# A change to a kernel

A Trainium2 kernel in raw Bass. Each change is traced through the code before it is run; then its result is given, and at the end why.

## The inputs

From the reference program:

~~~python
D_MODEL = 1024
BATCH = 1
SEQ = 512
DEPTH = 1
HEAD_DIM = 64
FOX_HEADS = 8
NSA_HEADS = 8
NSA_KV_GROUPS = 2
NSA_REP = NSA_HEADS // NSA_KV_GROUPS
CMP_BLOCK = 32
CMP_STRIDE = 16
CMP_HIDDEN = 256
SLC_BLOCK = 64
SLC_TOPK = 16
WINDOW = 512
Q_BLOCK = 128
REL_BUCKETS = 32
REL_MAX_DIST = 128
D_FF = 4 * D_MODEL
RMS_EPS = 1e-6
NEG_INF = -1e30
FORCED_SCORE = 1e4
SCALE = HEAD_DIM ** -0.5
FOX_W = FOX_HEADS * HEAD_DIM
NSA_W = NSA_HEADS * HEAD_DIM
KV_W = NSA_KV_GROUPS * HEAD_DIM
IN_SPLITS = (FOX_W, FOX_W, FOX_W, FOX_HEADS,
             NSA_W, KV_W, KV_W, KV_W, KV_W, KV_W, KV_W, 3 * NSA_HEADS,
             D_MODEL, D_MODEL)
IN_WIDTH = sum(IN_SPLITS)
N_META = 16
BLOCK = 128
PAD = BLOCK - N_META
WINDOW_2 = 128
A_HEADS = 8
A_KV_HEADS = 2
A_HEAD_DIM = 64
B_HEADS = 8
B_HEAD_DIM = 64
B_Q_RANK = 256
B_KV_RANK = 128
IDX_HEADS = 4
IDX_DIM = 64
TOPK_MAX = 256
N_BUCKETS = 32
MAX_DISTANCE = 128
TOTAL_HEADS = A_HEADS + B_HEADS
EPS = 1e-6
NEG = -1e30
def setup_inputs(seed=0):
    out = dict(first_inputs(seed))
    for name, value in second_inputs(seed + 1).items():
        if name != "x":
            out[name + "_2"] = value
    return out
def setup_inputs(seed=0):
    import zlib
    import numpy as np
    out = dict(_drawn_inputs(seed))
    spreads = {}
    factors = {'cmp_pe_k': 4.62,
     'b_gates_2': 8.0,
     'q_norm_g_2': 8.0,
     'kv_norm_g_2': 4.542,
     'idx_k_ln_g_2': 4.916,
     'idx_k_ln_b_2': 8.0,
     'sinks_2': 29.869,
     'rel_bias_2': 2.739,
     'ffn_norm_g_2': 3.489}
    for name, (base, spread) in spreads.items():
        noise = np.random.default_rng([zlib.crc32(name.encode()), seed]).standard_normal(out[name].shape)
        drawn = base * np.exp(spread * noise) if base else spread * noise
        out[name] = jnp.asarray(drawn.astype(out[name].dtype))
    for name, factor in factors.items():
        out[name] = (out[name] * factor).astype(out[name].dtype)
    return out
~~~

## The kernel

This version passes the check below. Parts that the changes do not touch are left out, as marked.

~~~python
from contextlib import ExitStack
import numpy as np
import concourse.bass as bass
from concourse import mybir
F = mybir.dt.float32
R = mybir.dt.float32r
BF = mybir.dt.bfloat16
ALU = mybir.AluOpType
ACT = mybir.ActivationFunctionType
AX = mybir.AxisListType
T = 512
NM = 16
# ... lines 13 to 26 left out
def tile_list():
# ... lines 28 to 50 left out
    t += [("br2a", i, 1024, True) for i in range(4)]
    t += [("br2b", i, 1024, True) for i in range(4)]
# ... lines 53 to 62 left out
        self.sem, self.first, self.stop, n = sem, {}, {}, 0
# ... lines 64 to 67 left out
    def at(self, stage, i=0):
        return self.first[stage] + i + 1
    def end(self, stage):
        return self.stop[stage]
def build(nc, d, out):
    tiles = tile_list()
    tid = {(name, i): j for j, (name, i, n, split) in enumerate(tiles)}
    pool_lo = ("bkv", "bq", "ak", "aq", "uq", "uk", "uv", "ga2", "gb2")
    results = {"uq": 4, "uk": 9, "uv": 5, "br2a": 2, "br2b": 2}
# ... lines 77 to 91 left out
    with ExitStack() as ctx:
        def sb(name, shape, dt=F):
            return ctx.enter_context(nc.sbuf_tensor(name, shape, dt))
        def sem(name):
            return ctx.enter_context(nc.semaphore(name))
        with nc.sbuf_tensor("AHL", [128, 16 * T], F) as AHL:
            pass
        Ah, Al = sb("Ah", [128, 8, T], R), sb("Al", [128, 8, T], R)
        with nc.sbuf_tensor("BHF", [128, 8, T], F) as BHF:
            pass
        Bh, Bl = sb("Bh", [128, 8, T], R), sb("Bl", [128, 8, T], R)
        with nc.sbuf_tensor("WW", [128, 2048 * SPL], F) as WW:
# ... lines 104 to 107 left out
        with nc.sbuf_tensor("ARR", [128, 20288], R) as ARR, nc.sbuf_tensor("CTR", [128, 2 * T], R) as CTR:
# ... lines 109 to 203 left out
        E2 = {"A": [AHL[:, c:c + 257] for c in (2688, 2952, 5856, 6832, 7104, 7376, 7648, 7920)],
              "B": [X[:, c:c + n] for X, c, n in ((AR, 17824, 528), (AR, 18352, 528), (AHL, 3328, 400), (AHL, 3728, 400),
                                                  (AHL, 4128, 272), (AHL, 4400, 272), (AHL, 4672, 144), (AHL, 4816, 144))]}
        PT2 = {"A": [(AHL, 0), (AHL, 896), (AHL, 1792), (AHL, 4960)], "B": [(AHL, 0), (AR, 12992), (AHL, 1664), (AR, 14656)]}
        EMA, PTMA = ([BHF[:, 7, c + w * i:c + w * i + w] for i in range(2)] for c, w in ((384, 64), (128, 128)))
        EMB = [CTX[:, 256 * i:256 * i + 256].rearrange("p (a c) -> p a c", a=4) for i in range(2)]
        PTM = [AR[:, 18880:19392], AHL[:, 4960:5472]]
        SM2 = AR[:, 19904:20224]
        IQ, IK = v3(8192, 4, 512), AR[:, 5248:5776]
        NMX2, RSM2, RCP2, NSK = (SM2[:, 8 * i:8 * i + 8] for i in range(4))
# ... lines 214 to 219 left out
        rl = [E2["B"][0], E2["B"][1]]
        GO = [AR[:, c:c + 512] for c in (3168, 3680, 4224, 4736, 17152)]
        G2 = [AHL[:, 6144 + 512 * i:6656 + 512 * i] for i in range(4)] + [AR[:, 6336 + 512 * i:6848 + 512 * i] for i in range(4)]
# ... lines 223 to 253 left out
        n_rc, n_rd = sem("n_rc"), sem("n_rd")
        n_g, n_gp, n_xf = sem("n_g"), sem("n_gp"), sem("n_xf")
        n_xg, n_xr, n_xp, n_x = sem("n_xg"), sem("n_xr"), sem("n_xp"), sem("n_x")
        n_mp, n_ma, n_md = sem("n_mp"), Sig(sem("n_ma"), ("squares", 1), ("high", 1)), Sig(sem("n_md"), ("gains", 1), ("low", 1), ("var", 1))
        d_rbo, d_rbi = sem("d_rbo"), sem("d_rbi")
        chunks_of = {"nk": 1, "nq": 2}
        v_sq = Sig(sem("v_sq"), ("nk", 1), ("nq", 2))
        v_ps, v_bc = Sig(sem("v_ps"), ("nk", 1), ("nq", 1)), Sig(sem("v_bc"), ("nk", 1), ("nq", 1))
        v_v, v_r = Sig(sem("v_v"), ("nk", 2), ("nq", 2)), Sig(sem("v_r"), ("nk", 2), ("nq", 2))
        v_nr, v_g = Sig(sem("v_nr"), ("nk", 3), ("nq", 3)), Sig(sem("v_g"), ("nk", 1), ("nq", 2))
        e_a = Sig(sem("e_a"), ("fv", 2), ("ik", 6), ("vb", 4))
        e_d = Sig(sem("e_d"), ("fv", 2), ("a2", 8), ("kv0", 3), ("kv1", 3), ("ik", 5), ("bkv", 2),
                  ("ikt", 2), ("bq", 2))
        e_z = Sig(sem("e_z"), ("fq", 4), ("fk", 4), ("ks", 1), ("kw", 1), ("nq", 4), ("g1", 16), ("ak", 2), ("aq", 4))
        g_tr, g_ac, g_dv = sem("g_tr"), Sig(sem("g_ac"), ("ln", 2), ("cr", 2), ("th", 1)), Sig(sem("g_dv"), ("fx", 5), ("lf", 6), ("cl", 2), ("gt", 1))
        c_xp, c_th, c_hp, c_tr, c_ht, c_mm, c_ev = (sem("c_xp"), sem("c_th"), sem("c_hp"), sem("c_tr"), sem("c_ht"),
                                                  sem("c_mm"), sem("c_ev"))
        split_of = (("fq", 8, 8), ("fk", 16, 8), ("ks", 4, 4), ("kw", 4, 4), ("nq", 8, 8))
        s_hi = Sig(sem("s_hi"), *[(nm, a) for nm, a, b in split_of])
        s_lo = Sig(sem("s_lo"), *[(nm, b) for nm, a, b in split_of])
        p_sc, p_mx, p_ex, p_rc, p_nm = sem("p_sc"), sem("p_mx"), sem("p_ex"), sem("p_rc"), sem("p_nm")
        p_tr, p_cd, p_ca, p_pv = sem("p_tr"), sem("p_cd"), sem("p_ca"), sem("p_pv")
        p_hi, p_lo = sem("p_hi"), sem("p_lo")
        q_sc, q_dv, q_ex, q_nm, q_tr, q_cp, q_z = (sem("q_sc"), sem("q_dv"), sem("q_ex"), sem("q_nm"), sem("q_tr"),
                                                   sem("q_cp"), sem("q_z"))
        split2 = (("ak", 8, 8), ("aq", 8, 8), ("uq", 8, 8), ("km", 1, 2), ("kb", 8, 8))
# ... lines 280 to 286 stand in the diff
        g_ev = sem("g_ev")
        g_sc = Sig(sem("g_sc"), ("gates", 16), ("sums", 8))
        d_go, d_gi = [sem(f"d_go{i}") for i in range(5)], [sem(f"d_gi{i}") for i in range(4)]
        m_dv = Sig(sem("m_dv"), (1, 24), ("a", 8), ("b", 8))
        m_hi = Sig(sem("m_hi"), (1, 8), (2, 8))
        m_lo = Sig(sem("m_lo"), (1, 8), (2, 8))
        m_wo = Sig(sem("m_wo"), (1, 8), (2, 8))
        f_re, f_sq, f_hi, f_lo, f_ad = sem("f_re"), sem("f_sq"), sem("f_hi"), sem("f_lo"), sem("f_ad")
        u_z, u_zr, u_th, u_t2, u_t3 = sem("u_z"), sem("u_zr"), sem("u_th"), sem("u_t2"), sem("u_t3")
        u_hi, u_lo, u_ad = sem("u_hi"), sem("u_lo"), sem("u_ad")
        i_iq, i_qz = sem("i_iq"), sem("i_qz")
        i_bg, i_ln, i_lr, i_tr, i_sc, i_re, i_dv = (sem("i_bg"), sem("i_ln"), sem("i_lr"), sem("i_tr"), sem("i_sc"),
                                                  sem("i_re"), sem("i_dv"))
        k_top, k_msk = sem("k_top"), sem("k_msk")
        groups1 = [("f", p, 0) for p in range(4)] + [("n", p, br) for p in range(4) for br in (1, 2)]
        units1 = [(x, 2 * p + w, br, qt) for x, p, br in groups1 for qt in (3, 2, 1, 0) for w in range(2)]
        U1 = len(units1)
        D_T, D_V = 6, 8
        PIECES = {0: 0, 2: 1, 4: 2}
        D_E = D_V + 5
        SC1 = (0, 1, 2, 6)
        def pair_of(j):
            x, p, br = groups1[j]
            return None if br == 1 else p if x == "f" else 4 + p
        def values_no(j):
            return j + 1 + max(j - 4, 0) // 2
        def pair_end(pair):
            j = [pair_of(i) for i in range(len(groups1))].index(pair)
            return values_no(j) + (pair > 3)
# ... lines 316 to 329 left out
        def unit2(i):
            x, h, qt = "AB"[i // 32], 2 * (i // 8 % 4) + i % 2, 3 - i % 8 // 2
            meta = NM if x == "B" or qt == 0 else 0
            return x, h, qt, meta + (128 * qt + 128 if x == "B" else 256 if qt else 128), meta
        def scores2_at(i):
            x, h, qt, n, meta = unit2(i)
            if x == "A":
# ... lines 337 to 347 left out
        def blocks2(i):
            x, h, qt, n, meta = unit2(i)
            return (n - meta) // 128
        def turned2_at(j, w):
            return PT2["AB"[j // 4]][2 * (j % 2) + w]
        def turned2(i):
            x, h, qt, n, meta = unit2(i)
            X, c0 = turned2_at(i // 8, i % 2)
            if x == "A":
                c0 += 256 * qt - 128 if qt else 0
                return X[:, c0:c0 + n - meta].rearrange("p (a c) -> p a c", c=128)
            c0 += 128 * qt
            return X[:, c0:c0 + 384 * (qt + 1)].rearrange("p (a c) -> p a c", c=384)[:, :, 0:128]
        index_of = [(qt, h) for qt in (3, 2, 1, 0) for h in range(4)]
        top_seq, top_by = [], []
        for n in range(28):
            ready, left = [qt for qt in (3, 2, 1, 0) if n >= 4 * (4 - qt)], {}
            for m in range(5 if n < 16 else 128):
                left = {qt: 32 - sum(q == qt for q, c in top_seq) for qt in ready}
                qt = max(ready, key=lambda q: (left[q] * SCw[q], q), default=None)
                if qt is not None and left[qt]:
                    top_seq.append((qt, 32 - left[qt]))
            top_by.append(len(top_seq))
        def gate_tile(n):
            return tid["ga2" if n % 2 == 0 else "gb2", n // 2]
# ... lines 373 to 387 stand in the diff
            return 3 if t % 4 == 1 else 7
        def piece_no(t):
            return mm_no[tid["uv", 0]] - 14 + (t + 1) // 2
        MASK_AT = {20: 0, 21: 1, 22: 2, 23: 3}
        AQB, UQB = (5, 1, 7, 2), (5, 1, 6, 4)
        def sync_program(sp):
            def weights(j):
                if j >= RAW:
                    p = j - RAW
                    if tiles[p][3]:
                        sp.wait_ge(w_hi, hi_no[p])
                        sp.wait_ge(w_lop if tiles[p][0] in pool_lo else w_lo, lo_no[p])
                    else:
                        sp.wait_ge(w_mm, mm_no[p])
                n = tiles[j][2]
                sp.dma_start(WR[j % RAW][:, 0:n], d["w"][j, :, 0:n]).then_inc(w_ld[j % RAW], 16)
            sp.dma_start(CST[:, :], d["cst"]).then_inc(d_cst, 16)
            for k in range(4):
                sp.dma_start(x3[:, 2 * k:2 * k + 2, 0:T], d["xT"][:, 2 * k:2 * k + 2, :]).then_inc(d_x[k], 16)
                if k < 2:
                    weights(k)
            def gate_out(n):
                sp.wait_ge(g_ev, n + 1)
                sp.dma_start(d["gt"][n, :, :], GO[n % 4 if n < 15 else 4]).then_inc(d_go[n % 4 if n < 15 else 4], 16)
            def gate_in(q):
                n = gates2[q]
                if q < 4:
                    sp.wait_ge(r_tr, 32)
                elif q < 8:
                    sp.wait_ge(r_sc, 48)
                else:
                    sp.wait_ge(m_dv.sem, m_dv.at("a", q - 8))
# ... lines 420 to 425 left out
            in_at = {tid["br2b", 0]: (0, 1, 2, 3), tid["br2b", 3]: (4, 5, 6, 7), tid["wo2", 0]: (8, 9, 10), tid["wo2", 1]: (11,),
# ... lines 427 to 439 left out
        def tensor_program(pe):
# ... lines 441 to 447 left out
                def at(k):
                    pe.wait_ge(n_hi.sem, n_hi.at(nm, k))
                    pe.wait_ge(n_lo.sem, n_lo.at(nm, k))
# ... lines 451 to 477 left out
            def tokmajor(j, ks, n, base, ready=None, beside=None, meta=False):
                kx = 0
                for q, cnt in enumerate(ks):
                    wh, wl = halves_ready(j + q)
                    for kk in range(cnt):
# ... lines 483 to 487 left out
                        for a in range(5 if meta else 4):
# ... lines 489 to 526 left out
                feat2(tid[wo, 0], hM, [bank(0), bank(1)], ready)
                for i in range(2, 8):
                    pe.wait_ge(m_wo.sem, m_wo.at(ph, i - 2))
                    feat(tid[wo, i], hM, 8, bank(i % 2))
            def part(ws, c, kk, o, start, stop):
                a, b = ws[0][:, c:c + 128], ws[1][:, c:c + 128]
                mm(o, a, Bh[:, kk, :], start, False)
                mm(o, a, Bl[:, kk, :], False, False)
                return mm(o, b, Bh[:, kk, :], False, stop)
            def merge1():
                for i in range(8):
                    for w, nm in ((0, "ga"), (1, "gb")):
                        if i > 1:
                            pe.wait_ge(m_th.sem, m_th.at(1, 2 * (i - 2) + w))
                        feat(tid[nm, i], hA, 8, bank(w + 4 * (i % 2)))
                    if i == 0:
                        pe.wait_ge(p_lo, 8)
                    if i > 1:
                        pe.wait_ge(m_dv.sem, m_dv.at(1, 3 * (i - 2) + 1))
                    ws = halves_ready(tid["br", i])
                    for k in range(8):
                        last = part(ws, 128 * k, k, bank(2 + 4 * (i % 2) + k // 4), k % 4 == 0, k % 4 == 3)
                    last.then_inc(w_mm, 1)
                pe.wait_ge(m_th.sem, m_th.end(1))
                outputs(1, "wo")
            def sliding_part(o):
# ... lines 553 to 564 stand in the diff
            def sparse_part(o, ks):
# ... lines 566 to 575 stand in the diff
                    last = part(ws, 512 * (o % 2) + 128 * k, 4 + k, bank(B_BANK[o]), k == 0, k == 3)
                if 3 in ks:
                    last.then_inc(w_mm, 1)
            def merge2():
                for o in range(4):
                    sparse_part(o, (3,))
                for o in range(4, 8):
                    sparse_part(o, (0, 1, 2, 3))
                pe.wait_ge(m_dv.sem, m_dv.at("b", 2))
                outputs(2, "wo2")
            def scores1(i):
                x, h0, br, qt = units1[i]
                q0, n = 128 * qt, 128 * qt + 128
                o = [bank(SC1[(i + w) % 4])[:, 0:n] for w in range(2)]
                for w in range(2):
                    h, r = h0 + w, hrows(h0 + w)
                    if i + w > 3:
                        pe.wait_ge(p_mx, i + w - 3)
                    if x == "f":
                        mm(o[w], QF[h][r, q0:q0 + 128], KFL[h // 2][r, 0:n], True, False)
                    else:
                        kh, kl = (KSH, KSL) if br == 1 else (KWH, KWL)
                        mm(o[w], QN[h][:, q0:q0 + 128], kh[h // 4][:, 0:n], True, False)
                        mm(o[w], QN[h][:, q0:q0 + 128], kl[h // 4][:, 0:n], False, True).then_inc(p_sc, 1)
                if x == "f":
# ... lines 601 to 616 left out
            def values1(j, piece):
                x, p, br = groups1[j]
                pair = p + (4 if x == "n" else 0)
                if piece == 0:
                    copied1(8 * j + 1)
                    copied1(8 * j + 7)
                    if pair and br < 2:
                        pe.wait_ge(p_lo, pair)
# ... lines 625 to 632 left out
            def values_c(pair):
                g, r = pair // 2, slice(64 * (pair % 2), 64 * (pair % 2) + 64)
# ... lines 635 to 687 left out
            def scores2(i):
                x, h0, qt, n, meta = unit2(i)
                q0, o = 128 * qt, [scores2_at(i), scores2_at(i + 1)]
                q = [(QA if x == "A" else QB)[h0 + w][:, q0:q0 + 128] for w in range(2)]
                for w in range(2):
                    if i + w > 2:
                        pe.wait_ge(r_mx, scores2_free(i + w))
                    if x == "A":
                        g, k0 = (h0 + w) // 4, max(q0 - 128, 0)
                        if meta:
                            mm(o[w][:, 0:NM], q[w], KAM[g], True, False)
                            mm(o[w][:, 0:NM], q[w], KAML[g], False, True)
                        mm(o[w][:, meta:n], q[w], KA[g][:, k0:k0 + n - meta], True, False)
                        mm(o[w][:, meta:n], q[w], KAL[g][:, k0:k0 + n - meta], False, True).then_inc(r_sc, 1)
# ... lines 702 to 710 left out
                if x == "B":
                    for w in range(2):
# ... lines 713 to 716 left out
                        last.then_inc(r_sc, 1)
            def parts2(n):
                return [(0, NM), (NM, n)] if n > T else [(0, n)]
            def copied2(i):
                by_d, n = copy_no2(i)
                pe.wait_ge(r_cd if by_d else r_ca, n)
            def transposes2(i):
                x, h, qt, n, meta = unit2(i)
                pe.wait_ge(r_nm, i + 1)
                if i == 0:
                    pe.wait_ge(h_lo.sem, h_lo.end("uq"))
                if i > 1:
                    copied2(i - 2)
                if i % 8 == 1 and 1 < i < 34:
                    pe.wait_ge(r_mc, i // 8)
                if i % 8 == 7:
                    pair = i // 8
                    pe.wait_ge(r_em, 2 * pair + 2 if x == "A" else 8 * pair - 16)
                if i % 8 == 7 and x == "A":
                    pe.transpose(bank(5)[0:64, 128:256], EMA[pair % 2], ident).then_inc(r_mt, 1)
                for m in range(blocks2(i)):
                    c0 = meta + 128 * m
                    last = pe.transpose(bank(4 + i % 2)[:, 128 * m:128 * m + 128], E2[x][i % 8][:, c0:c0 + 128], ident)
                last.then_inc(r_tr, 1)
                if i % 8 == 7 and x == "B":
                    if pair == 4:
# ... lines 743 to 749 stand in the diff
            def values2(j, piece):
                x, p = "AB"[j // 4], j % 4
                if piece == 0:
                    copied2(8 * j + 1)
                    copied2(8 * j + 7)
                    if j:
                        pe.wait_ge(r_lo, j)
                for m in (((0,), (2,), (1, 3)) if x == "A" else ((0,), (1,), (2, 3)))[piece]:
                    for w in range(2):
                        h, (X, c0) = 2 * p + w, turned2_at(j, w)
                        o = bank(6)[hrows(h), :]
                        if x == "A":
                            n = 256 if m < 3 else 128
                            mm(o[:, 128 * m:128 * m + n], AV[:, m, 64 * (h // 4):64 * (h // 4) + 64],
                               X[:, c0 + 256 * m:c0 + 256 * m + n], m == 0, False)
                        else:
                            mm(o[:, 128 * m:T], VB[:, m, 64 * h:64 * h + 64], X[:, c0 + 512 * m:c0 + 512 + 384 * m], m == 0, False)
                if piece < 2:
                    return
                pe.wait_ge(r_mc, j + 1)
                if x == "A":
                    last = mm(bank(6)[:, 0:128], AVM[:, p // 2, :], PTMA[j % 2][0:64, :], False, True)
                else:
                    last = mm(bank(6), VBM[:, p, :], PTM[j % 2][0:64, :], False, True)
                last.then_inc(r_pv, 1)
            def projection(t):
                what, i = PROJ_AT[t]
# ... lines 777 to 779 left out
                elif PROJ_AT[t - 4][0] == "km":
                    pe.wait_ge(h_lo.sem, h_lo.end("km"))
                elif PROJ_AT[t - 4][0] == "kb":
                    pe.wait_ge(h_lo.sem, h_lo.at("kb", PROJ_AT[t - 4][1]))
                else:
                    pe.wait_ge(e_a.sem, e_a.at("vb", PROJ_AT[t - 4][1]))
# ... lines 786 to 799 left out
            def attention2():
                for t in range(U2 + D_E):
                    if t < U2 and t % 2 == 0:
                        scores2(t)
                    if t in PROJ_AT:
                        projection(t)
                    if t in A_AT:
                        sliding_part(A_AT[t])
# ... lines 808 to 996 left out
        def scalar_program(ac):
            split_at = [0]
            def split_to(J):
                while split_at[0] <= min(J, len(tiles) - 1):
                    j = split_at[0]
                    split_at[0] += 1
                    if not tiles[j][3]:
                        continue
                    n, p = tiles[j][2], (hi_no[j] - 1) % SPL
                    ac.wait_ge(w_ld[j % RAW], 16 * (j // RAW + 1))
                    if hi_no[j] > SPL:
                        ac.wait_ge(w_mm, mm_no[by_hi[hi_no[j] - SPL]])
                    ac.copy(WH[p][:, 0:n], WR[j % RAW][:, 0:n]).then_inc(w_hi, 1)
# ... lines 1010 to 1070 left out
            def high1(pair):
                ac.wait_ge(p_pv, pair_end(pair))
                ac.copy(Bh[:, pair, :], bank(5)).then_inc(p_hi, 1)
            def compressed(t):
                if t == C_EV:
                    ac.wait_ge(c_mm, 1)
                    ac.activation(KCH, bank(7)[:, 256:320], ACT.Copy, scale=0.5).then_inc(c_ev, 1)
                for qt in range(4):
                    if t == step_c(qt, 3):
                        ac.wait_ge(q_dv, 6 * qt + 3)
                        ac.activation(EC[qt], EC[qt], ACT.Exp).then_inc(q_ex, 1)
                    if t == step_c(qt, 13):
                        ac.wait_ge(q_tr, qt + 1)
                        ac.copy(PTC[:, :, 128 * qt:128 * qt + 128],
                                bank(7)[:, 0:256].rearrange("p (g c) -> p g c", g=2)).then_inc(q_cp, 1)
            def attention1():
                for t in range(U1 + D_E + 1):
                    if 0 <= t - D_T < U1:
                        copies1(t - D_T)
                    if t < U1:
                        exps1(t)
                    compressed(t)
                    if t > D_E and (t - D_E) % 8 == 7 and pair_of((t - D_E) // 8) is not None:
                        high1(pair_of((t - D_E) // 8))
                    if t == U1 // 2:
                        split_to(tid["ga", 0])
            def exps2(i):
                x, h, qt, n, meta = unit2(i)
# ... lines 1099 to 1106 stand in the diff
                    return
                j = i // 8
                ac.wait_ge(r_tr, i + 1)
                if j > 1:
                    ac.wait_ge(r_pv, j - 1)
                ac.copy(turned2(i), bank(4 + i % 2)[:, 0:128 * blocks2(i)].rearrange("p (a c) -> p a c", c=128)).then_inc(r_ca, 1)
            def copies_m(pair):
                ac.wait_ge(r_mt, pair + 1)
                if pair > 1:
                    ac.wait_ge(r_pv, pair - 1)
                ac.copy(PTM[pair % 2][0:64, :], bank(7)[0:64, :]).then_inc(r_mc, 1)
            def attention2():
                for t in range(U2 + D_E + 1):
                    if 0 <= t - D_T < U2:
                        copies2(t - D_T)
                        if (t - D_T) % 8 == 7 and t - D_T > 31:
# ... lines 1123 to 1130 stand in the diff
                        ac.copy(Bh[:, pair, :], bank(6)).then_inc(r_hi, 1)
                    for q in TANH_AT.get(t, ()):
                        gate2(q)
                    if t in SPLIT_AT:
                        split_to(tid[SPLIT_AT[t]])
            def projected(t):
                (what, i), b = PROJ_AT[t], bank(piece_bank(t))
                ac.wait_ge(w_mm, piece_no(t))
                if what == "km":
                    for s in range(4):
                        ac.wait_ge(d_go[s], 64 if s < 3 else 48)
                    ac.activation(KBA[:, :, 0:NM], b[:, 0:H * NM].rearrange("p (a c) -> p a c", a=H), ACT.Copy,
                                  scale=1.0).then_inc(h_hi.sem, 1)
                elif what == "kb":
                    ac.activation(KBA[:, i, NM:TM], b, ACT.Copy, scale=1.0).then_inc(h_hi.sem, 1)
                elif what == "vb":
                    ac.wait_ge(n_x, 8)
                    evac(VB[:, i, :], b, 1.0)
                else:
                    ac.wait_ge(h_z, 2)
                    for w in range(2):
                        ac.copy(VBM[32 * w:32 * w + NM, :, 64 * w:64 * w + 64],
                                b[0:NM, :].rearrange("p (a d) -> p a d", a=4)[:, :, 64 * w:64 * w + 64]).then_inc(h_vm, 1)
            def gate2(q):
                G, n = G2[q % 8], CS2[:, 280 + q:281 + q]
# ... lines 1156 to 1161 left out
            def merge1():
                for i in range(8):
                    for w, name in ((0, "ga"), (1, "gb")):
# ... lines 1165 to 1167 left out
                        if i > 1:
                            ac.wait_ge(m_dv.sem, m_dv.at(1, 3 * (i - 2) + w))
                        ac.activation(GS[sl], bank(w + 4 * (i % 2)), ACT.Tanh, scale=0.5).then_inc(m_th.sem, 1)
                    split_to(tid["br", i] + 2)
                    if i:
                        ac.wait_ge(m_dv.sem, m_dv.at(1, 3 * (i - 1) + 2))
                        high(1, i - 1)
                ac.wait_ge(m_dv.sem, m_dv.at(1, 23))
# ... lines 1176 to 1400 left out
        def vector_program(dv):
            split_at = [0]
            def split_to(J):
                while split_at[0] <= min(J, len(tiles) - 1):
                    j = split_at[0]
                    split_at[0] += 1
                    if not tiles[j][3] or tiles[j][0] in pool_lo:
                        continue
                    n, p = tiles[j][2], (hi_no[j] - 1) % SPL
                    dv.wait_ge(w_hi, hi_no[j])
                    dv.tensor_tensor(WL[p][:, 0:n], WR[j % RAW][:, 0:n], WH[p][:, 0:n].bitcast(F),
                                     ALU.subtract).then_inc(w_lo, 1)
# ... lines 1413 to 1517 left out
            def low1(pair):
                dv.wait_ge(p_hi, pair + 1)
                dv.tensor_tensor(Bl[:, pair, :], bank(5), Bh[:, pair, :].bitcast(F), ALU.subtract).then_inc(p_lo, 1)
# ... lines 1521 to 1551 left out
                    if t == step_c(qt, 4):
                        dv.wait_ge(q_ex, qt + 1)
                        dv.tensor_reduce(RSC[qt], E3, AX.X, ALU.add).then_inc(q_dv, 1)
                        dv.wait_ge(g_dv.sem, g_dv.at("gt"))
                        dv.wait_ge(q_dv, n0 + 4)
                        dv.reciprocal(NMC[qt], RSC[qt]).then_inc(q_dv, 1)
                        dv.wait_ge(q_dv, n0 + 5)
                        dv.scalar_tensor_tensor(out=RSC[qt], in0=NMC[qt], scalar=vals[:, qt:qt + 1], in1=GT[:, qt, :, 0],
                                                op0=ALU.mult, op1=ALU.mult).then_inc(q_dv, 1)
            def attention1():
                for t in range(U1 + D_E + 1):
                    if t < U1:
                        maxima1(t)
                    if 0 <= t - 1 < U1:
                        reciprocals1(t - 1)
                    if 0 <= t - D_T < U1:
                        copies1(t - D_T)
                    compressed(t)
                    if t > D_E and (t - D_E) % 8 == 7 and pair_of((t - D_E) // 8) is not None:
                        low1(pair_of((t - D_E) // 8))
                    if t == U1 // 2:
                        split_to(tid["ga", 0])
            def maxima2(i):
                x, h, qt, n, meta = unit2(i)
                q0, c = 128 * qt, i % 8
# ... lines 1577 to 1582 stand in the diff
            def reciprocals2(i):
                c = i % 8
                dv.wait_ge(r_ex, i + 1)
                dv.reciprocal(RCP2[:, c:c + 1], RSM2[:, c:c + 1]).then_inc(r_rc, 1)
                x, h, qt, n, meta = unit2(i)
                if meta:
                    j = i // 8
                    dv.wait_ge(h_z, 4 if x == "A" else 6)
                    if j > (1 if x == "A" else 5):
                        dv.wait_ge(r_mt, j - 1)
                    m = EMA[j % 2] if x == "A" else EMB[j % 2][:, qt, :]
                    dv.wait_ge(r_rc, i + 1)
                    dv.tensor_scalar(m[:, 32 * (i % 2):32 * (i % 2) + NM], E2[x][c][:, 0:NM], RCP2[:, c:c + 1], None,
                                     ALU.mult).then_inc(r_em, 1)
            def copies2(i):
                if not copy_no2(i)[0]:
                    return
                j = i // 8
                dv.wait_ge(r_tr, i + 1)
                if j > 1:
                    dv.wait_ge(r_pv, j - 1)
                dv.tensor_copy(turned2(i), bank(4 + i % 2)[:, 0:128 * blocks2(i)].rearrange("p (a c) -> p a c", c=128)).then_inc(r_cd, 1)
            def projected(t):
                (what, i), b = PROJ_AT[t], bank(piece_bank(t))
                if what == "km":
                    dv.wait_ge(h_hi.sem, h_hi.end("km"))
                    for w in range(2):
                        r = slice(64 * w, 64 * w + 64)
                        dv.tensor_tensor(KBLA[r, :, 0:NM], b[r, 0:H * NM].rearrange("p (a c) -> p a c", a=H)[:, w:H:2, :],
                                         KBA[r, w:H:2, 0:NM].bitcast(F), ALU.subtract).then_inc(h_lo.sem, 1)
                elif what == "kb":
                    r = hrows(i)
                    dv.wait_ge(h_hi.sem, h_hi.at("kb", i))
                    dv.tensor_tensor(KBLA[r, i // 2, NM:TM], b[r, :], KBA[r, i, NM:TM].bitcast(F), ALU.subtract).then_inc(h_lo.sem, 1)
            def attention2():
                for t in range(U2 + D_E + 1):
                    if t in MASK_AT:
                        qt = MASK_AT[t]
                        if qt == 0:
                            dv.wait_ge(d_go[4], 16)
                        dv.wait_ge(k_top, 128)
                        dv.tensor_scalar(SMK[:, so[qt]:so[qt] + SCw[qt]], AR[:, SCo[qt]:SCo[qt] + SCw[qt]], -2e38, NEG, ALU.is_gt,
                                         ALU.mult).then_inc(k_msk, 1)
                    if t < U2:
                        maxima2(t)
                    if 0 <= t - 1 < U2:
                        reciprocals2(t - 1)
                    if 0 <= t - D_T < U2:
                        copies2(t - D_T)
                        if (t - D_T) % 8 == 7 and t - D_T < 32:
                            pair = (t - D_T) // 8
                            dv.wait_ge(r_mt, pair + 1)
# ... lines 1635 to 1642 stand in the diff
                        dv.tensor_tensor(Bl[:, pair, :], bank(6), Bh[:, pair, :].bitcast(F),
# ... lines 1644 to 1651 stand in the diff
                dv.scalar_tensor_tensor(out=MG[:, o, :], in0=G2[o], scalar=1.0, in1=bank(A_BANK[o]), op0=ALU.add,
                                        op1=ALU.mult).then_inc(m_dv.sem, 1)
            def gated_b(o):
                result(tid["br2b", o // 2], o % 2)
                dv.wait_ge(m_th.sem, m_th.at(2, 8 + o))
                dv.scalar_tensor_tensor(out=G2[o], in0=G2[o], scalar=1.0, in1=bank(B_BANK[o]), op0=ALU.add,
                                        op1=ALU.mult).then_inc(m_dv.sem, 1)
            def low(ph, k):
                dv.wait_ge(m_hi.sem, m_hi.at(ph, k))
                dv.scalar_tensor_tensor(out=MGL[ph][k], in0=MG[:, k, :], scalar=0.5, in1=MGH[ph][k].bitcast(F), op0=ALU.mult,
                                        op1=ALU.subtract).then_inc(m_lo.sem, 1)
            def merge1():
                for i in range(8):
                    for w, name in ((0, "ga"), (1, "gb")):
                        split_to(tid[name, i] + 2)
                        result(tid[name, i])
                        if i + w == 0:
                            dv.wait_ge(d_rbi, 16)
                        scaled(bank(w + 4 * (i % 2)), RBG[1])
                    split_to(tid["br", i] + 2)
                    if i:
                        low(1, i - 1)
                    result(tid["br", i])
                    for w in range(2):
                        sl = 2 * (i % 2) + w
                        dv.wait_ge(m_th.sem, m_th.at(1, 2 * i + w))
                        dv.scalar_tensor_tensor(out=T1[sl], in0=GS[sl], scalar=1.0, in1=bank(2 + 4 * (i % 2) + w),
                                                op0=ALU.add, op1=ALU.mult).then_inc(m_dv.sem, 1)
                    s0 = 2 * (i % 2)
                    dv.wait_ge(m_dv.sem, m_dv.at(1, 3 * i + 1))
                    dv.tensor_tensor(MG[:, i, :], T1[s0], T1[s0 + 1], ALU.add).then_inc(m_dv.sem, 1)
                low(1, 7)
                outputs(1, "wo", "m1", d_xr, gv[1])
            def merge2():
                for o in range(4):
                    gated_b(o)
                    if o % 2:
                        split_to(tid["br2b", 3] + o // 2)
# ... lines 1690 to 1958 left out
            dv.tensor_scalar(NSK, CS2[:, 272:280], -1.0, None, ALU.mult).then_inc(r_ns, 1)
# ... lines 1960 to 1977 left out
            dv.wait_ge(r_ns, 1)
# ... lines 1979 to 2019 left out
        def pool_program(pl):
# ... lines 2021 to 2097 left out
            pl.dma_start(x3[:, :, T:TM], d["meta"]).then_inc(d_meta, 16)
# ... lines 2099 to 2113 left out
            pl.wait_ge(n_xp, 1)
            pl.tensor_tensor(u, u, VX, ALU.mult).then_inc(n_xp, 1)
            pl.wait_ge(n_xp, 2)
            pl.tensor_scalar(u, u, -0.5, 1.5, ALU.mult, ALU.add).then_inc(n_xp, 1)
            pl.wait_ge(n_xp, 3)
            pl.tensor_tensor(VX, u, rr, ALU.mult).then_inc(n_xp, 1)
            weights_low(tid["bq", 1])
            pl.wait_ge(n_xp, 4)
            for k in range(8):
                pl.wait_ge(n_xg, k + 1)
                pl.tensor_tensor(x3[:, k, 0:T], x3[:, k, 0:T], VX, ALU.mult).then_inc(n_x, 1)
                if k % 2:
                    weights_low(gate_tile(k // 2))
            pl.wait_ge(n_x, 8)
            pl.dma_start(d["x2"], x3[:, :, 0:T]).then_inc(d_x2o, 16)
            weights_low(gate_tile(4))
            toeplitz(BA, 8, 399, 256, d_ba)
            weights_low(gate_tile(5))
            pl.wait_ge(d_x2o, 16)
            toeplitz(BBX, 16, 127, TM, d_bb)
            for j in range(gate_tile(6), gate_tile(15) + 1):
                weights_low(j)
            weights_low(tid["uk", 0])
            weights_low(tid["uv", 0])
            pl.memset(VBM, 0.0).then_inc(h_z, 1)
# ... lines 2139 to 2161 stand in the diff
                if i == 36:
                    pl.wait_ge(d_rbo, 32)
                    reload_root(2)
                pl.wait_ge(r_rc, i + 1)
                E = E2[x][i % 8][:, meta:n]
                pl.tensor_scalar(E, E, RCP2[:, i % 8:i % 8 + 1], None, ALU.mult).then_inc(r_nm, 1)
                if i in SCALE_AT:
                    scale2(SCALE_AT[i])
            pl.wait_ge(r_mx, U2)
            pl.dma_start(x3[:, :, 0:T], d["x2"]).then_inc(d_x2i, 16)
            for q in range(6, 16):
                scale2(q)
            for o in range(8):
                pl.wait_ge(m_dv.sem, m_dv.at("b", o))
                pl.tensor_tensor(MG[:, o, :], MG[:, o, :], G2[o], ALU.add).then_inc(g_sc.sem, 1)
            add_squares("m2")
            for m in range(sum(SIZES2)):
                s = m % 4
                pl.wait_ge(u_z, m + 1)
                if m > 3:
                    pl.wait_ge(u_t2, m - 3)
                pl.tensor_tensor(ZR[s], RT[2 * s], RB["m2"], ALU.mult).then_inc(u_zr, 1)
            add_squares("fin")
            pl.wait_ge(n_nr.sem, n_nr.end("fin"))
            for k in range(5, 8):
                pl.wait_ge(n_xf, k - 4)
                pl.tensor_tensor(OUT[:, k, :], XG[:, k - 5, :], RB["fin"], ALU.mult).then_inc(n_gp, 1)
        with nc.Block() as block:
            block.sync(sync_program)
            block.tensor(tensor_program)
            block.vector(vector_program)
            block.scalar(scalar_program)
            block.gpsimd(pool_program)
def columns(w, c0, n=128):
    k = w.shape[0] // 128
    return w[:, c0:c0 + n].reshape(k, 128, n).transpose(1, 0, 2).reshape(128, k * n)
def rows(w, k0, nk):
    n = w.shape[1]
    return w[128 * k0:128 * (k0 + nk)].reshape(nk, 128, n).transpose(1, 0, 2).reshape(128, nk * n)
# ... lines 2201 to 2210 left out
def layout(a):
# ... lines 2212 to 2221 left out
    for j, (name, i, n, _) in enumerate(tiles):
# ... lines 2223 to 2237 left out
        elif name in ("br2a", "br2b"):
            w = a["w_branch_a_2" if name == "br2a" else "w_branch_b_2"][0]
# ... lines 2240 to 2290 left out
    return {"w": pack, "xT": fm(a["x"][0]), "meta": fm(a["meta_tokens_2"]), "cst": cst, "cs1": cs1, "cs2": cs2,
# ... lines 2292 to 2308 left out
~~~

## The check

Each version is built for the chip and then run in the instruction-level simulator with its race detector on. The run must end, and the outputs must be finite and agree with the reference within bounds. A version can fail by a data race, a semaphore race, a deadlock, NaN or inf, wrong values, a read of memory that it has not written, or a refusal by the build. The simulator fills memory that was never written with NaN and refuses most reads of bytes that still belong to an earlier tile.

## Change 1, to the kernel above

~~~diff
--- before.py
+++ after.py
@@ -280,7 +280,7 @@
         h_hi = Sig(sem("h_hi"), *[(nm, a) for nm, a, b in split2])
         h_lo = Sig(sem("h_lo"), *[(nm, b) for nm, a, b in split2])
         h_z, h_vm = sem("h_z"), sem("h_vm")
-        r_sc, r_mx, r_sk, r_ex, r_rc, r_nm = sem("r_sc"), sem("r_mx"), sem("r_sk"), sem("r_ex"), sem("r_rc"), sem("r_nm")
+        r_sc, r_mx, r_ex, r_rc, r_nm = sem("r_sc"), sem("r_mx"), sem("r_ex"), sem("r_rc"), sem("r_nm")
         r_tr, r_cd, r_ca, r_pv = sem("r_tr"), sem("r_cd"), sem("r_ca"), sem("r_pv")
         r_em, r_mt, r_mc, r_hi, r_lo, r_ns = sem("r_em"), sem("r_mt"), sem("r_mc"), sem("r_hi"), sem("r_lo"), sem("r_ns")
         m_th = Sig(sem("m_th"), (1, 16), (2, 16))
@@ -373,15 +373,15 @@
         def gate_bank(n):
             return n % 2 if n < 8 else (4, 0, 6, 4, 3, 0, 3, 7)[n - 8]
         gates2 = [2 * i for i in range(8)] + [2 * i + 1 for i in range(8)]
-        A_AT = {46: 0, 49: 1, 56: 2, 63: 3, 64: 4, 65: 5, 67: 6, 68: 7}
+        A_AT = {46: 0, 55: 1, 63: 2, 64: 3, 65: 4, 66: 5, 67: 6, 71: 7}
         B_AT = {70: 0, 72: 1, 74: 2, 75: 3}
-        A_BANK, B_BANK = (7, 7, 7, 7, 1, 3, 0, 2), (1, 3, 0, 2, 4, 5, 7, 6)
-        SCALE_AT = {41: 0, 43: 1, 49: 2, 56: 3, 58: 4, 60: 5}
-        TANH_AT = {45: (0,), 48: (1,), 55: (2,), 62: (3,), 63: (4,), 64: (5,), 66: (6,), 67: (7,), 70: (8,), 71: (9,), 72: (10,),
+        A_BANK, B_BANK = (7, 7, 7, 1, 3, 0, 2, 7), (1, 3, 0, 2, 4, 5, 7, 6)
+        SCALE_AT = {41: 0, 50: 1, 56: 2, 58: 3, 60: 4}
+        TANH_AT = {45: (0,), 54: (1,), 62: (2,), 63: (3,), 64: (4,), 65: (5,), 67: (6,), 68: (7,), 70: (8,), 71: (9,), 72: (10,),
                    73: (11,), 77: (12, 13, 14, 15)}
-        GATED_AT = {48: 0, 51: 1, 58: 2, 65: 3, 66: 4, 67: 5, 69: 6, 70: 7}
-        SPLIT_AT = {26: ("br2a", 0), 29: ("br2a", 1), 34: ("br2a", 2), 53: ("br2a", 3), 65: ("br2b", 0), 67: ("br2b", 1),
-                    70: ("br2b", 2)}
+        GATED_AT = {48: 0, 57: 1, 65: 2, 66: 3, 67: 4, 68: 5, 69: 6, 73: 7}
+        SPLIT_AT = {36: ("br2a", 0), 43: ("br2a", 1), 51: ("br2a", 2), 57: ("br2a", 3), 65: ("br2b", 0), 68: ("br2b", 1),
+                    73: ("br2b", 2)}
         PROJ_AT = {1: ("km", 0), 3: ("kb", 0), 5: ("kb", 1), 7: ("kb", 2), 9: ("kb", 3), 11: ("kb", 4), 13: ("kb", 5), 15: ("kb", 6),
                    17: ("kb", 7), 19: ("vb", 0), 21: ("vb", 1), 23: ("vb", 2), 25: ("vb", 3), 27: ("vm", 0)}
         def piece_bank(t):
@@ -553,12 +553,10 @@
                 ws = halves_ready(tid["br2a", o // 2])
                 if o == 0:
                     pe.wait_ge(r_lo, 4)
-                if o < 4:
-                    pe.wait_ge(r_mc, (5, 5, 6, 7)[o])
-                    if o == 1:
-                        pe.wait_ge(m_dv.sem, m_dv.at("a", 0))
+                if A_BANK[o] == 7:
+                    pe.wait_ge(r_mc, 5 + min(o, 3))
                 else:
-                    pe.wait_ge(r_mx, 57 + o)
+                    pe.wait_ge(r_mx, 58 + o)
                 for k in range(4):
                     last = part(ws, 512 * (o % 2) + 128 * k, k, bank(A_BANK[o]), k == 0, k == 3)
                 last.then_inc(w_mm, 1)
@@ -566,10 +564,8 @@
                 ws = halves_ready(tid["br2b", o // 2])
                 if 0 in ks:
                     pe.wait_ge(r_lo, 7)
-                    if o < 4:
-                        pe.wait_ge(m_dv.sem, m_dv.at("a", 4 + o))
-                    if o == 6:
-                        pe.wait_ge(r_mc, 8)
+                    if o < 4 or o == 6:
+                        pe.wait_ge(m_dv.sem, m_dv.at("a", 3 + o if o < 4 else 7))
                 if 3 in ks:
                     pe.wait_ge(r_lo, 8)
                 for k in ks:
@@ -743,7 +739,7 @@
                         pe.wait_ge(h_vm, 2)
                     else:
                         pe.wait_ge(r_mc, pair)
-                        pe.wait_ge(m_dv.sem, m_dv.at("a", pair - 4))
+                        pe.wait_ge(m_dv.sem, m_dv.at("a", pair - 5))
                     for a in range(4):
                         last = pe.transpose(bank(7)[0:64, 128 * a:128 * a + 128], EMB[pair % 2][:, a, :], ident)
                     last.then_inc(r_mt, 1)
@@ -1099,8 +1095,6 @@
                 c = i % 8
                 E = E2[x][c][:, 0:n + (x == "A")]
                 ac.wait_ge(r_mx, i + 1)
-                if x == "A":
-                    ac.wait_ge(r_sk, i // 2 + 1)
                 ac.activation(E, E, ACT.Exp, bias=NMX2[:, c:c + 1], scale=-1.0, accum_out=RSM2[:, c:c + 1]).then_inc(r_ex, 1)
             def copies2(i):
                 if copy_no2(i)[0]:
@@ -1123,8 +1117,8 @@
                             copies_m((t - D_T) // 8)
                     if t < U2:
                         exps2(t)
-                    if t - 1 in PROJ_AT:
-                        projected(t - 1)
+                    if t in PROJ_AT:
+                        projected(t)
                     if t > D_E and (t - D_E) % 8 == 7:
                         pair = (t - D_E) // 8
                         ac.wait_ge(r_pv, pair + 1)
@@ -1577,6 +1571,8 @@
                 dv.wait_ge(r_sc, i + 1)
                 if i > 7 and not 32 <= i < 40:
                     dv.wait_ge(r_tr, i - 7)
+                if x == "A":
+                    dv.tensor_copy(E2[x][c][:, n:n + 1], NSK[:, h:h + 1])
                 bias = BBX[:, h, 384 - q0:TM] if x == "B" else BA[:, h, 0 if qt else 112:256]
                 dv.tensor_tensor_reduce(E2[x][c][:, 0:n], scores2_at(i), bias, -1.0, NSK[:, h:h + 1] if x == "A" else 3e38,
                                         ALU.add, ALU.min, NMX2[:, c:c + 1]).then_inc(r_mx, 1)
@@ -1635,8 +1631,8 @@
                             if pair > 1:
                                 dv.wait_ge(r_pv, pair - 1)
                             dv.tensor_copy(PTMA[pair % 2][0:64, :], bank(5)[0:64, 128:256]).then_inc(r_mc, 1)
-                    if t - 3 in PROJ_AT:
-                        projected(t - 3)
+                    if t - 1 in PROJ_AT:
+                        projected(t - 1)
                     if t > D_E and (t - D_E) % 8 == 7:
                         pair = (t - D_E) // 8
                         dv.wait_ge(r_hi, pair + 1)
@@ -1644,8 +1640,8 @@
                                          ALU.subtract).then_inc(r_lo, 1)
                     if t in GATED_AT:
                         gated_a(GATED_AT[t])
-                    if t in SPLIT_AT:
-                        split_to(tid[SPLIT_AT[t]])
+                    if t - 2 in SPLIT_AT:
+                        split_to(tid[SPLIT_AT[t - 2]])
             def gated_a(o):
                 result(tid["br2a", o // 2], o % 2)
                 dv.wait_ge(m_th.sem, m_th.at(2, o))
@@ -2139,23 +2135,13 @@
             pl.wait_ge(w_mm, mm_no[gate_tile(15)])
             for i in range(2):
                 pl.memset(EMA[i], 0.0).then_inc(h_z, 1)
-            def sinks(i):
-                x, h, qt, n, meta = unit2(i)
-                c, s = ((2688, 264), (5856, 976), (7104, 272), (7648, 272))[i % 8 // 2]
-                if i > 7:
-                    pl.wait_ge(r_tr, i - 6)
-                pl.tensor_copy(AHL[:, c + n:c + n + s + 1:s], NSK[:, h:h + 2]).then_inc(r_sk, 1)
             def scale2(q):
                 if q == 0:
                     pl.wait_ge(d_rbi, 32)
                 pl.wait_ge(d_gi[q % 4], 16 * (q // 4 + 1))
                 pl.tensor_tensor(G2[q % 8], G2[q % 8], RBG[2], ALU.mult).then_inc(g_sc.sem, 1)
-            pl.wait_ge(r_ns, 1)
-            sinks(0)
             for i in range(U2):
                 x, h, qt, n, meta = unit2(i)
-                if i % 2 == 0 and i < 30:
-                    sinks(i + 2)
                 if i in (26, 28):
                     pl.wait_ge(r_sc, 16)
                     pl.memset(EMB[i // 2 % 2], 0.0).then_inc(h_z, 1)
~~~

### Trace

1. Hunks in order.
 - Semaphore `r_sk` goes.
 - The tables for second-layer output parts change: `A_AT`, `A_BANK` (bank 7 for o=0,1,2,7; banks 1,3,0,2 for o=3..6), `SCALE_AT`, `TANH_AT`, `GATED_AT`, `SPLIT_AT`.
 - `sliding_part` waits: `r_mc` 5+min(o,3) on bank 7, else `r_mx` 58+o.
 - `sparse_part` waits: `m_dv` "a" 3+o for o<4, "a" 7 for o=6.
 - The B meta transposes wait for "a" pair-5.
 - `exps2` loses its `r_sk` wait.
 - Scalar `projected` runs at t, vector's at t-1.
 - Vector writes the sink column of `E2` with a `tensor_copy` that has no increment.
 - Vector splits run two trips after scalar's.
 - Pool loses `sinks` and its `r_ns` wait.

2. `r_sk`: are all uses gone? The declaration, scalar's wait and pool's increment all go, and no other printed line names it.

3. The sink column. For A, n=256 (qt>0) or 144 (qt=0), and `E2["A"]` slots hold 257 columns, so `n:n+1` fits.
 - Value: the old code copied `NSK[:, h:h+2]` to the columns of units i and i+1. `unit2` gives h=2*(i//8%4)+i%2, so `NSK[:, h:h+1]` per unit is the same data.
 - Reuse: for i=8, `dv.wait_ge(r_tr, 1)` means transposes of unit 0 are done. They waited `r_nm`, behind `r_rc`, behind `r_ex`, so scalar has finished the old column.
 - `NSK` itself is written by vector with `r_ns`, and `dv.wait_ge(r_ns, 1)` follows it.

4. Does scalar see the copy? The copy has no increment, but the next vector instruction, `tensor_tensor_reduce`, increments `r_mx`, and `exps2` waits `r_mx` i+1. The Trainium skill's VectorE page says the queue is strict FIFO and a next op does not start until the pipe empties, while warning about same-engine read-after-write. The reduce writes `[0:n]` and does not read column n, so that warning does not bite. The completion of the later instruction covers the copy.

5. Bank 7, o=0,1,2,7. Meta copies for pairs 4..7 come on scalar at t=45, 53, 61, 69 (`t - D_T` = 39, 47, 55, 63), making `r_mc` 5, 6, 7, 8. The parts are at t=46 (wait 5), 55 (6), 63 (7), 71 (5+3=8). Transposes of pair 5 overwrite bank 7 after "a" 0, pair 6 after "a" 1, pair 7 after "a" 2. Those are the readers of o=0, 1, 2, at vector t=48, 57, 65. Each write has its reader before it, and no cycle shows.

6. Banks 1,3,0,2 for o=3..6: waits `r_mx` 61, 62, 63, 64. The old code gave the same bank with the same count (o=4: 57+4=61 on bank 1). Then `sparse_part`, o=0..3 on banks 1,3,0,2, waits "a" 3..6, the matching readers. o=6 on bank 7 waits "a" 7, the reader of A part 7. These close.

7. `w_mm` order. Parts run o=0..7 at t=46..71, and sparse parts without block 3 do not increment, so A still precedes B. Splits: scalar 36, 43, 51, 57, vector 38, 45, 53, 59, against first uses at 46, 63, 65, 67. For br2b: 65/67 against 70, and 68/70 against 74. All are earlier. SPL and RAW are in lines left out, so slot reuse cannot be counted.

8. `projected`. Scalar at t waits `piece_no(t)`, which tensor issues in the same trip. Vector at t+1 waits `h_hi`. Tensor's printed waits for a following projection are `h_lo` and `e_a`, which only arrive sooner. It holds.

9. `SCALE_AT`, by hand. Old: {41:0, 43:1, 49:2, 56:3, 58:4, 60:5}, six gates, then after the loop `for q in range(6, 16): scale2(q)`. New: {41:0, 50:1, 56:2, 58:3, 60:4}, five gates. Does any hunk start the range at 5? The last hunk ends at the `EMB` memset, and the range line stands unchanged. So pool runs q=0,1,2,3,4,6,...,15, and `scale2(5)` is never issued.

10. What `scale2(5)` held:
 - `pl.wait_ge(d_gi[1], 32)`, the wait for the DMA that fills `G2[5]`;
 - the multiply of `G2[5]` by `RBG[2]`;
 - one increment of `g_sc`.

 `TANH_AT` has `65: (5,)`, so scalar runs `gate2(5)` on `G2[5]`. Its body is mostly left out. The natural wait, from `Sig`, is `g_sc` "gates" at 5, value 6. That value now comes from `scale2(6)`, which waited on `d_gi[2]` ≥ 32.

11. Does anything else order the DMA of gate 5 before that access? `scale2(9)` is pool's next wait on `d_gi[1]` (48), but it is the ninth increment, after the sixth. Sync issued the load of gate 6 after that of gate 5, yet the DMA page of the Trainium skill says DMAs on one queue are not ordered and only the full completion count shows data landed. So scalar touches `G2[5]` with no printed wait on the count of gate 5's own load: likely a data race. The value would also be unscaled.

12. Counts downstream: `g_sc` has ("gates", 16), ("sums", 8), 24 in all, and now 23 arrive. Each later gate's tanh waits one scale too far: gate 7 takes the increment of `scale2(8)`, and gate 15 must take the first sum's. A wait on the last sum (24) could never be met. Those waits are in omitted lines, but a hang at the end is likely if the run gets that far.

13. Pool's other removed waits: its `r_ns` wait served `NSK` only, and pool no longer reads `NSK`. The `r_tr` waits in `sinks` guarded the sink columns only.

14. Weighing. The sink move, the bank rotation and the splits close. The fault is the gate index dropped from `SCALE_AT` while the tail still starts at 6. It is likely met first when scalar's `gate2(5)` touches `G2[5]` without a printed wait on its own load; the short `g_sc` count comes afterwards as a hang, and wrong values come last. The forecast is a failure, most likely reported as a data race on `G2[5]`, with a deadlock as the second choice.

Verdict before the run: it fails with a data race (chance of passing: 4 in 100).

### Result

The version deadlocked.

~~~text
DeadlockException: Deadlock detected!
simulate(): machine quiescent with 10 timeline(s) still parked — deadlock:
  Core 0: ACT is stuck at I-14327 (Activation, kernel.py:1155): g_sc (Sem217) is 23 and must be >= 24. Everything found on this core that adds to it has run; PL I-15331 (TensorTensor, kernel.py:2162) is the last in program order.
  Core 0: DVE is stuck at I-11999 (TensorScalarPtr, kernel.py:1657): m_hi (Sem228) is 15 and must be >= 16. ACT I-14327 (Activation, kernel.py:1155) would add 1, but ACT is stuck at it.
  Core 0: PE is stuck at I-7369 (EventSemaphore, just before kernel.py:442): m_hi (Sem228) is 15 and must be >= 16. ACT I-14327 (Activation, kernel.py:1155) would add 1, but ACT is stuck at it.
  Core 0: PL is stuck at I-15333 (TensorTensor, kernel.py:2025): n_sq (Sem134) is 32 and must be >= 34. ACT I-14330 (Activation, kernel.py:1017) would add 1, but comes 2 instructions after I-14327, where ACT is stuck; 15 more instructions would add to it.
  Core 0: SP is stuck at I-653 (EventSemaphore, just before kernel.py:403): w_hi (Sem127) is 161 and must be >= 162. ACT I-14333 (TensorCopy, kernel.py:1005) would add 1, but comes 4 instructions after I-14327, where AC
~~~

## Trying a fix

Steps 9 and 12 found it: `g_sc` is 23 where ACT needs 24, the missing increment being `scale2(5)`. DVE, PE, PL and SP wait behind ACT; SP's line is cut. The repair must issue that call once, in order; the tail preserves the new `SCALE_AT`.

~~~diff
--- before.py
+++ after.py
@@ -2156,5 +2156,5 @@
             pl.wait_ge(r_mx, U2)
             pl.dma_start(x3[:, :, 0:T], d["x2"]).then_inc(d_x2i, 16)
-            for q in range(6, 16):
+            for q in range(len(SCALE_AT), 16):
                 scale2(q)
             for o in range(8):
~~~

The tail now starts at 5, so all sixteen gates are scaled in order and `g_sc` reaches 24. `gate2(5)` in trip 65 then waits for pool's tail, which needs `r_mx` and `r_rc` at 64; scalar and vector supply these by trip 64, so no cycle shows. A race hidden by the deadlock remains possible, for instance from a wait in left-out lines. A pass is likelier than not. Chance of passing: 84 in 100.

The patched version passed the check.

The run confirms that issuing the missing scale removes the deadlock and that no race stood behind it in this check; the patched version was not run on a chip. The patch cures the fault and gives up no part of the change. An entry for gate 5 in `SCALE_AT` was another place, untested. That `gate2(5)` waits for its scale is a guess at left-out lines.

## Why change 1 failed

The rule is arithmetic in the code: a wait above the total of its increments is never met. Before the change, six entries in `SCALE_AT` and the ten calls in the tail covered all sixteen gates, which kept the total whole; nothing else tied the table to the range. A chip would hang too (not run); the hang page of the Trainium skill lists unsatisfiable semaphore waits as a cause.

The trace in hindsight. Step 14 went wrong in ranking: "most likely reported as a data race on `G2[5]`". Steps 10 and 11 assumed that `gate2(5)` waits on `g_sc` at 6, in a line that is not printed, and that nothing covers the load; the failing run reported no race. A proven shortfall in a count should rank above a possible race. The printed `("sums", 8)` puts eight increments at the very end of `g_sc`, and a wait for the last sum, unprinted but shown by the message, makes the hang certain on every schedule. Before the run that wait was as unprinted as the one in `gate2`, but the race also needed that no other wait covered the load.

Step 12 called the hang "likely if the run gets that far", a fair hedge while those waits were unprinted. Step 4 misplaces a source: the strict FIFO queue is stated on the TensorE and PSUM pages, and the VectorE page says that the pipe drain is not a data-visibility fence. The patched version keeps the copy without an increment and passed. That the scale of gate 5 was never issued in the failing version follows from step 9.

To carry over. When a schedule table loses an entry whose remainder is issued by a separate range, check that table and range together cover every index once, and total the increments against the largest wait, here the total of the `Sig` declaration. Rank a shortfall against a final wait above a race that depends on unprinted waits.
